# Transformer stack with SSD, attention, conformer layers and top-two experts

A Trainium2 kernel in raw Bass, and a series of changes to it. Each change is traced through the code, then its result is given.

The kernel runs one program per engine, ordered by counting semaphores: `S[...]` between engines, and `fin`, with which an engine waits for its own instruction. The sync engine streams weights through a ring of seven slots; `ready[s]` announces a filled slot and `chunks_used` a consumed one. The dense layers run first, with matmuls into eight PSUM banks that the scalar and vector engines empty. A router then chooses two experts per token, and an expert loop of `n_iter` trips gathers up to 128 tokens through a selection matrix, applies one expert and adds the weighted result into `fe`. The trip count is read from memory, after `router_done`, by each engine that uses it.

## The inputs

The reference program's inputs, by name, type and shape:

~~~text
x: float32 [1, 256, 1024]
meta_tokens: float32 [16, 1024]
norm_pre: float32 [1, 1024]
w_in: float32 [1, 1024, 11312]
conv_w: float32 [1, 4, 3072]
conv_b: float32 [1, 3072]
dt_bias: float32 [1, 32]
a_log: float32 [1, 32]
d_skip: float32 [1, 32]
ssd_norm: float32 [1, 2048]
fgate_bias: float32 [1, 16]
gate_bias: float32 [1, 2048]
w_proj_ssd: float32 [1, 2048, 1024]
w_proj_att: float32 [1, 1024, 1024]
w_out: float32 [1, 1024, 1024]
norm_post: float32 [1, 1024]
p_2: float32 [2, 1, 256, 256]
ln_in_g_2: float32 [1024]
ln_in_b_2: float32 [1024]
w_in_2: float32 [2, 1024, 2560]
b_in_2: float32 [2, 2560]
conv_w_2: float32 [2, 31, 512]
conv_b_2: float32 [2, 512]
conv_ln_g_2: float32 [2, 512]
conv_ln_b_2: float32 [2, 512]
rpb_2: float32 [2, 8, 15, 31]
w_out_2: float32 [2, 1024, 1024]
b_out_2: float32 [2, 1024]
ln1_g_2: float32 [2, 1024]
ln1_b_2: float32 [2, 1024]
ffn_w1_2: float32 [1, 1024, 2816]
ffn_w3_2: float32 [1, 1024, 2816]
ffn_w2_2: float32 [1, 2816, 1024]
w_router_2: float32 [1, 1024, 8]
moe_w1_2: float32 [1, 8, 1024, 3584]
moe_w3_2: float32 [1, 8, 1024, 3584]
moe_w2_2: float32 [1, 8, 3584, 1024]
ple_w_2: float32 [2, 256, 1024]
ple_gate_w_2: float32 [2, 1024, 1024]
ple_gate_b_2: float32 [2, 1024]
ln2_g_2: float32 [2, 1024]
ln2_b_2: float32 [2, 1024]
~~~

## The kernel

This version passes the check below. Parts that the changes do not touch are left out, as marked.

~~~python
from contextlib import ExitStack
import numpy as np
import concourse.bass as bass
from concourse import mybir
ALU = mybir.AluOpType
ACT = mybir.ActivationFunctionType
AX = mybir.AxisListType
F32 = mybir.dt.float32
I32 = mybir.dt.int32
P = 128
D = 1024
KT = D // P
SEQ, META = 256, 16
L = SEQ + META
EPS, LN_EPS = 1e-6, 1e-5
ALPHA = 4.0 ** 0.25
D_SSD, CONV_DIM, H_SSD, GROUPS, STATE, HD = 2048, 3072, 32, 4, 128, 64
GH = H_SSD // GROUPS
CONV_K = 4
H_ATT = 16
CONV_CH, CONV_K2, PAD2 = 512, 31, 15
N_HEADS = 8
GRID_W, WIN_C, ROWS = 64, 16, SEQ // 64
D_FF, D_FFE, N_EXP, D_PLE = 2816, 3584, 8, 256
FF_TILES = D_FF // P
FF_STEPS = FF_TILES // 2
E_STEPS = D_FFE // 512
NEG = -1e30
RING = 7
CHUNK = 2048
E_CHUNKS = 6 * E_STEPS
SECONDS = (2 * SEQ) // (P + 1)
LISTS = N_EXP + SECONDS
L1_CHUNKS = 60
N_DENSE = L1_CHUNKS + 19 + 3 * FF_STEPS + 19
FIRST_SLOT = N_DENSE % RING
C_ID, C_TO, C_ST, C_NEG, C_IOTA, C_WIN, C_TOM = 0, 128, 384, 512, 640, 768, 832
C_ALL = C_TOM + L
V_PRE, V_CW, V_CB, V_SN, V_L = 0, 8, 104, 128, 144
VL_BG, VL_BA, VL_BK, VL_BQ, VL_W, VL_CB, VL_G, VL_B, VL_N = 0, 4, 8, 12, 16, 140, 144, 148, 152
V_RT = V_L + 2 * VL_N
V_SM = V_RT + KT * N_EXP
V_ALL = V_SM + KT * 48
R_B, R_A, R_D, R_ALL = 0, 48, 80, 112
ROWS_OF = {"gate_ssd": 0, "gate_att": 1, "norm_post": 2, "ln_in_g": 3, "ln_in_b": 4,
           "b_out": 0, "ln1_g": 1, "ln1_b": 2, "ple_b": 3, "ln2_g": 4, "ln2_b": 5}
class Count:
    def __init__(self, sem):
        self.sem, self.n = sem, 0
    def on(self, ins, by=1):
        ins.then_inc(self.sem, by)
        self.n += by
        return ins
def build(nc, x, meta, consts, vecs, srow, rows, bv, tbias, pT, w_dense, w_moe, out):
    with ExitStack() as ctx:
        def sb(name, shape, dt=F32):
            return ctx.enter_context(nc.sbuf_tensor(name, shape, dt))
        def sem(name):
            return ctx.enter_context(nc.semaphore(name))
        def count(name):
            return Count(sem(name))
# ... lines 62 to 81 left out
        acsT = sb("acsT", [H_SSD, 2 * P])
        ncT = sb("ncT", [H_ATT, L])
        nmax = sb("nmax", [P, 4])
        rsum = sb("rsum", [P, 2, H_ATT])
        rinv = sb("rinv", [P, 2, H_ATT])
        bst = sb("bst", [P, 2, 2, 6])
        mv = sb("mv", [P, 2, 2])
        rstd = sb("rstd", [P, 2])
        lg = sb("lg", [P, 2, N_EXP])
        oh = sb("oh", [P, 2, 2, N_EXP])
        rt = sb("rt", [P, 2, N_EXP])
        ru = sb("ru", [P, 2, N_EXP])
        v12 = sb("v12", [P, 2, 2])
        vix = sb("vix", [P, 2])
        g12 = sb("g12", [P, 2, 2])
        asg = sb("asg", [P, 2, N_EXP])
        posm = sb("posm", [P, 2, LISTS + 1])
        posx = sb("posx", [P, 2, N_EXP])
        gat = sb("gat", [P, 2, LISTS + 1])
        big = sb("big", [P, 3, N_EXP])
        plan = sb("plan", [P, 1 + SECONDS])
        plan_i = sb("plan_i", [P, 1 + SECONDS], I32)
        arena = sb("arena", [P, 25664])
        def at(off, *shape):
            n = int(np.prod(shape))
            v = arena[:, off:off + n]
            if len(shape) == 2:
                return v.rearrange("p (a b) -> p a b", a=shape[0])
            return v
        uT = at(0, KT, L)
        hn, hnm, junk, hm = at(2176, 2, D), at(4224, D), at(5248, D), at(6272, D)
        xs, xsm = at(2176, 2, D_SSD), at(6272, D_SSD)
        bcT = at(8320, 8, L)
        btk, btm = at(10496, 512), at(11008, 512)
# ... lines 116 to 148 left out
        ps = [ctx.enter_context(nc.psum_tensor(f"bank{b}", [P, 512], F32)) for b in range(8)]
        def many(ap, n, axis=-1):
            axis = axis % (len(ap.shape) + 1)
            a = ap.unsqueeze(axis)
            shape = list(a.shape)
            shape[axis] = n
            return a.to_broadcast(shape)
        TILE_COLS = [slice(META, META + P), slice(META + P, L), slice(0, META)]
        TILE_ROWS = [P, P, META]
# ... lines 158 to 165 left out
        S = {n: count(n) for n in (
            "sq_pre hn_ready uT_ps uT_act uT_dve small_ps small_x small_l small_ready cum_ps cum_ready "
            "cum_exp cum_exp_in wst_ready proj_ps conv_done silu_done xs_ps xs_done "
            "gt_ps gtm_ready s0_ps s1_ps hst_ready abc_ps clamp_done exp_done m_ready yd_ps yo_ps y_done "
            "xst_ready xdt_ready dx_ready z_ps zs_ready u_ready usq_ready un_ready uT2_ps uT2_done "
            "gate_ps gate_in gate_done wps_ps merged1 kq_ps kq_done v_ps v_done za_ps za_done "
            "sc_ps sc_max sc_exp pt_ps pt_done pv_ps o_ready oT_ps oT_done wpa_ps merged2 mT_ps mT_done "
            "wo_ps wo_sq post_done "
            "ln_done hT_ps hT_done p_ps p_act p_dve conv_ready vv_ps vv_done cm_ps cm_done cq_done cv_ps "
            "cn_ready cat_done s_ps s_in s_exp t_ps t_done a_ps a_ready aT_ps aT_done mix_ps mix_done "
            "pg_ps pg_in pg_sig pp_ps ple_done f1_ps f3_ps f_sl f_hid f_out f_added "
            "pow_in pow_done rl_ps r_v r_e r_asg r_pos router_done "
            "m_h1 m_sl m_h3 m_hid m_tr m_hT m_w2 m_sel m_wt m_w m_g m_xga m_xgv m_ya m_yv m_cb m_fe"
        ).split()}
        primed = ("m_sl", "m_hT", "m_ya", "m_hid", "m_fe", "m_yv", "m_w2", "m_cb", "m_tr")
        def prime(eng, *names):
            for name in names:
                S[name].on(eng.nop())
        def wait(eng, name, value):
            if name in primed:
                value = value + 1
            if isinstance(value, int):
                assert value >= 0
                if value == 0:
                    return
            eng.wait_ge(S[name].sem, value)
        block = ctx.enter_context(nc.Block())
        @block.sync
        def _(sp):
            for s in range(RING):
                sp.dma_start(ring[:, s, :], w_dense[s]).then_inc(ready[s], 16)
            turns = N_DENSE // RING
            with sp.Fori(1, turns) as t:
                for s in range(RING):
                    sp.wait_ge(chunks_used.sem, (t - 1) * RING + s + 1)
                    sp.dma_start(ring[:, s, :], w_dense[bass.ds(t * RING + s, 1)].rearrange("a p n -> p (a n)")) \
                        .then_inc(ready[s], 16)
            for c in range(turns * RING, N_DENSE):
                sp.wait_ge(chunks_used.sem, c - RING + 1)
                sp.dma_start(ring[:, c % RING, :], w_dense[c]).then_inc(ready[c % RING], 16)
            def expert(i, e):
                with sp.Fori(0, E_CHUNKS // RING) as t:
                    for k in range(RING):
                        sp.wait_ge(chunks_used.sem, i * E_CHUNKS + t * RING + (N_DENSE - RING + k + 1))
                        s = (FIRST_SLOT + k) % RING
                        sp.dma_start(ring[:, s, :],
                                     w_moe[bass.ds(e * E_CHUNKS + t * RING + k, 1)].rearrange("a p n -> p (a n)")) \
                            .then_inc(ready[s], 16)
            with sp.Fori(0, N_EXP) as e:
                expert(e, e)
            wait(sp, "router_done", 1)
            n = sp.value_load(plan_i[0:1, 0:1], min_val=N_EXP, max_val=LISTS)
            for k in range(SECONDS):
                e = sp.value_load(plan_i[0:1, 1 + k:2 + k], min_val=0, max_val=N_EXP - 1)
                with sp.If(n > N_EXP + k):
                    expert(N_EXP + k, e)
            for j in range(2):
                wait(sp, "ln_done", 2 * 5 - 1 + j)
                sp.dma_start(out[j * P:(j + 1) * P, :], h[:, j, :]).then_inc(stored, 16)
            sp.wait_ge(stored, 32)
        @block.gpsimd
        def _(pool):
            def load_row(name, index, turn=0):
                s = ROWS_OF[name]
                pool.dma_start(row[:, s, :], rows[index:index + 1, :].to_broadcast([P, D])).then_inc(row_in[s], 16)
            for n, name in enumerate(("gate_ssd", "gate_att", "norm_post", "ln_in_g", "ln_in_b")):
                load_row(name, n)
            load_row("ln2_b", 5 + 5)
            def power(ap, n):
                wait(pool, "pow_in", S["pow_done"].n + 1)
                S["pow_done"].on(pool.tensor_tensor(ap, ap, neg_half[:, 0:1].to_broadcast([P, n]), ALU.pow))
            power(rs[:, 0:3], 3)
            wait(pool, "xs_done", 20)
            wait(pool, "wst_ready", 1)
            v4 = "p (r q) -> p r q"
            def weighted(g):
                c, hs = slice(512 * g, 512 * g + 512), slice(GH * g, GH * g + GH)
                wait(pool, "s1_ps", g)
                pool.tensor_tensor(xstm[0:META].rearrange(v4, r=GH), xsm[0:META, c].rearrange(v4, r=GH),
                                   many(wst[0:META, 0, hs], HD), ALU.mult)
                S["xst_ready"].on(pool.tensor_tensor(xst.rearrange(v4, r=GH), xs[:, 0, c].rearrange(v4, r=GH),
                                                     many(wst[:, 1, hs], HD), ALU.mult))
# ... lines 248 to 302 left out
        def _(pe):
            taken, over = [0], [0]
            def chunk():
                c = taken[0]
                taken[0] += 1
                pe.wait_ge(ready[c % RING], 16 * (c // RING + 1))
                return ring[:, c % RING, :]
            def features(n_tiles, bank, src, cols, free, done, after=None):
                for f in range(n_tiles):
                    if f % 2 == 0:
# ... lines 313 to 322 left out
            def give(n):
                over[0] += n
            def mm(out_, lhsT, rhs, start, stop, **more):
                ins = pe.matmul(out_, lhsT, rhs, start=start, stop=stop, **more)
                if not stop and over[0]:
                    chunks_used.on(ins, over[0])
                    over[0] = 0
                return ins
            def half_columns(src_tiles, banks, done, between=None):
                for half in range(2):
                    w = chunk().rearrange("p (k n) -> p k n", k=4)
# ... lines 334 to 341 left out
                    if between and not half:
                        between()
            def rows_out(src, n_k, first_bank, done, wait_k=None):
                for k in range(n_k):
                    if k % 2 == 0:
# ... lines 347 to 373 left out
            def turn(f):
                wait(pe, "silu_done", f + 1)
                wait(pe, "xs_done", max(f - 1, 0))
                src = xsT[:, f % 2, :] if f < 16 else bcT[:, f - 16, :]
                b = ps[4 + f % 2]
# ... lines 379 to 382 left out
            def cumulate():
                wait(pe, "small_ready", 1)
                lf = [dtf[0:TILE_ROWS[t], t, 32:48] for t in range(3)]
                ad = [adt[0:TILE_ROWS[t], t, :] for t in range(3)]
                for j in range(2):
                    pe.matmul(ps[6][:, 32 * j:32 * j + 32], triu, ad[j], start=True, stop=True, skip_group_check=True)
                pe.matmul(ps[6][0:META, 64:96], triu[0:META, 0:META], ad[2], start=True, stop=True,
                          skip_group_check=True)
                pe.matmul(ps[6][:, 96:128], ones[0:META, :], ad[2], start=True, stop=True, skip_group_check=True)
                pe.matmul(ps[6][:, 128:160], ones, ad[0], start=True, stop=True, skip_group_check=True)
                for j in range(2):
                    pe.matmul(ps[7][0:H_SSD, P * j:P * j + P], ad[j], triu, start=True, stop=True,
                              skip_group_check=True)
                pe.matmul(ps[0][0:H_ATT, META + P:L], lf[1], triu, start=True, stop=False, skip_group_check=True)
                pe.matmul(ps[0][0:H_ATT, META:L], lf[0], triu_ones, start=False, stop=False, skip_group_check=True)
                S["cum_ps"].on(pe.matmul(ps[0][0:H_ATT, 0:L], lf[2], meta_ones, start=False, stop=True,
                                         skip_group_check=True))
            def after_xbc(f):
                if f == 4:
                    cumulate()
                if f >= 2 and f - 2 < 20:
                    turn(f - 2)
            features(24, lambda f: 1 + f % 3, uT, (0, L),
                     lambda f: wait(pe, "conv_done", max(f - 2, 0)), S["proj_ps"], after_xbc)
            wait(pe, "conv_done", 24)
            wait(pe, "silu_done", 24)
            wait(pe, "xs_done", 20)
            wait(pe, "cum_ready", 1)
            def turn_u(n):
                wait(pe, "un_ready", n + 1)
                wait(pe, "uT2_done", n)
                for i in range(4):
                    ins = pe.transpose(ps[7][:, i * P:(i + 1) * P], yb[:, n % 2, i * P:(i + 1) * P], ident)
                S["uT2_ps"].on(ins)
            def chunk_decay(g, j):
                wait(pe, "clamp_done", 2 * g + j)
                for r in range(GH):
                    hh = GH * g + r
                    ins = pe.matmul(ps[3 + r // 4][:, (r % 4) * P:(r % 4 + 1) * P],
                                    ident[0:H_SSD, hh:hh + 1].to_broadcast([H_SSD, P]),
                                    acsT[:, j * P:(j + 1) * P], start=True, stop=True, skip_group_check=True)
                S["abc_ps"].on(ins)
# ... lines 425 to 449 left out
                def middle(g=g):
                    chunk_decay(g, 1)
                    ssd_y(g, 0)
                    if g:
                        turn_u(2 * g - 1)
# ... lines 455 to 466 left out
            def kq_free(f):
                if f < 4:
                    wait(pe, "gate_in", 4)
                wait(pe, "kq_done", max(f - 3, 0))
            features(8, lambda f: f % 4, uT, (0, L), kq_free, S["kq_ps"])
            features(8, lambda f: f % 4, uT, (META, L), lambda f: wait(pe, "kq_done", f + 5), S["kq_ps"])
# ... lines 473 to 485 left out
            def klen(j):
                return META + P * (j + 1)
            def scores(u):
                j, hh = divmod(u, H_ATT)
                r, n = slice((hh % 2) * HD, (hh % 2 + 1) * HD), klen(j)
                wait(pe, "sc_exp", max(u - 1, 0))
                b = ps[u % 2]
                pe.matmul(b[:, n - P:n], ident, neg_future, start=True, stop=False, skip_group_check=True)
# ... lines 494 to 497 left out
            def turn_p(u):
                j = u // H_ATT
                wait(pe, "sc_exp", u + 1)
                wait(pe, "pt_done", max(u - 1, 0))
                b, pr = ps[2 + u % 2], prb[:, u % 3, :]
                for i in range(j + 1):
                    pe.transpose(b[:, i * P:(i + 1) * P], pr[:, META + i * P:META + (i + 1) * P], ident)
                S["pt_ps"].on(pe.transpose(b[0:META, 2 * P:3 * P], pr[:, 0:META], ident))
            def weigh(u):
# ... lines 507 to 509 left out
                if u % 8 == 0:
                    wait(pe, "o_ready", max(q - 1, 0))
                o, c = ps[4 + q % 2][:, (hh % 8) * HD:(hh % 8 + 1) * HD], slice(hh * HD, (hh + 1) * HD)
                pe.matmul(o, pTm[0:META, u % 2, :], vm[0:META, c], start=True, stop=False, skip_group_check=True)
# ... lines 514 to 517 left out
            def turn_o(q):
                j, n = divmod(q, 2)
                wait(pe, "o_ready", q + 1)
                wait(pe, "oT_done", q)
                for i in range(4):
                    ins = pe.transpose(ps[6][:, i * P:(i + 1) * P], oy[:, j, n * 512 + i * P:n * 512 + (i + 1) * P],
                                       ident)
                S["oT_ps"].on(ins)
            U = 2 * H_ATT
# ... lines 527 to 548 left out
            def turn_h(n):
                for j in range(2):
                    wait(pe, "ln_done", 2 * n + j + 1)
                    for half in range(2):
                        for i in range(4):
                            c = slice((4 * half + i) * P, (4 * half + i + 1) * P)
                            ins = pe.transpose(ps[2 * j + half][:, i * P:(i + 1) * P], h[:, j, c], ident)
                        S["hT_ps"].on(ins)
            def layer(i):
# ... lines 558 to 561 left out
                def free(f):
                    if f >= 4:
                        if f < 8 or f >= 12:
                            wait(pe, "p_act", 12 * i + (f - 4 if f < 8 else f - 8) + 1)
                        else:
                            wait(pe, "p_dve", 4 * i + f - 8 + 1)
# ... lines 568 to 581 left out
                def scores2(u):
                    j, hh = divmod(u, N_HEADS)
                    r = slice((hh % 2) * HD, (hh % 2 + 1) * HD)
                    wait(pe, "s_in", 16 * i + max(u - 1, 0))
                    S["s_ps"].on(pe.matmul(ps[u % 2][:, 0:SEQ], q2[r, hh // 2, j * P:(j + 1) * P], k2[r, hh // 2, :],
                                           start=True, stop=True))
                def turn2(u):
                    wait(pe, "s_exp", 16 * i + u + 1)
                    wait(pe, "t_done", 16 * i + max(u - 1, 0))
                    for b in range(2):
                        ins = pe.transpose(ps[2 + u % 2][:, b * P:(b + 1) * P], sc2[:, u % 3, b * P:(b + 1) * P],
                                           ident)
                    S["t_ps"].on(ins)
# ... lines 595 to 637 left out
            def hidden(s):
                w1, w3 = (chunk().rearrange("p (k n) -> p k n", k=KT) for _ in range(2))
                for f in (2 * s, 2 * s + 1):
                    for w, b, free, done in ((w1, 0, "f_sl", "f1_ps"), (w3, 2, "f_hid", "f3_ps")):
                        wait(pe, free, max(f - 1, 0))
                        for k in range(KT):
                            ins = mm(ps[b + f % 2][:, 0:SEQ], w[:, k, (f % 2) * P:(f % 2 + 1) * P], hT[:, k, :],
# ... lines 645 to 675 left out
            pe.matmul(ps[1][:, 8:16], ones, asg[:, 0, :], start=False, stop=True, skip_group_check=True)
            pe.matmul(ps[1][:, 16:24], ones, asg[:, 0, :], start=True, stop=False, skip_group_check=True)
            S["r_pos"].on(pe.matmul(ps[1][:, 16:24], ones, asg[:, 1, :], start=False, stop=True,
                                    skip_group_check=True))
            def gather(i):
                wait(pe, "m_sel", i + 1)
                for k in range(KT):
                    for j in range(2):
                        ins = pe.matmul(ps[6 + k // 4][:, (k % 4) * P:(k % 4 + 1) * P], h[:, j, k * P:(k + 1) * P],
                                        sel[:, j, :], start=j == 0, stop=j == 1, skip_group_check=True)
                S["m_g"].on(ins)
            def expert_chunk(i, n):
                s = (N_DENSE + n) % RING
                pe.wait_ge(ready[s], i * (16 * E_CHUNKS // RING) + 16 * ((N_DENSE + n) // RING + 1))
                return ring[:, s, :]
            gather(0)
            wait(pe, "router_done", 1)
            n_iter = pe.value_load(plan_i[0:1, 0:1], min_val=N_EXP, max_val=LISTS)
            prime(pe, "m_w2", "m_cb", "m_tr")
            assert over[0] == 1
            with pe.Fori(0, n_iter) as i:
                n = [0]
                def columns(bank, done):
                    for half in range(2):
                        w = expert_chunk(i, n[0]).rearrange("p (k n) -> p k n", k=4)
                        n[0] += 1
                        for k in range(4):
                            kk = 4 * half + k
                            ins = mm(ps[bank][:, :], xgT[:, kk, :], w[:, k, :], start=kk == 0, stop=kk == KT - 1)
                        if half:
                            S[done].on(ins)
                        give(1)
                def turn_hid(j):
                    wait(pe, "m_hid", i * E_STEPS + j + 1)
                    wait(pe, "m_hT", i * E_STEPS + j)
                    if j == 0:
                        wait(pe, "m_fe", i * 4)
                    for b in range(4):
                        ins = pe.transpose(ps[4][:, b * P:(b + 1) * P], hid[:, b * P:(b + 1) * P], ident)
                    S["m_tr"].on(ins)
                def second(j):
                    wait(pe, "m_hT", i * E_STEPS + j + 1)
                    if j == 0:
                        wait(pe, "m_ya", i * 1)
                        wait(pe, "m_yv", i * 1)
                    for half in range(2):
                        w = expert_chunk(i, n[0]).rearrange("p (k n) -> p k n", k=2)
# ... lines 723 to 733 left out
                for j in range(E_STEPS):
                    wait(pe, "m_sl", i * E_STEPS + j)
                    columns(0, "m_h1")
                    if j == 0:
                        wait(pe, "m_fe", i * 4)
                        for t in range(2):
                            ins = pe.transpose(ps[5][:, t * P:(t + 1) * P], selg[:, t, :], ident)
                        S["m_wt"].on(ins)
                    else:
                        turn_hid(j - 1)
                    wait(pe, "m_hid", i * E_STEPS + j)
                    columns(1, "m_h3")
                    if j:
# ... lines 747 to 749 left out
                second(E_STEPS - 1)
                wait(pe, "m_ya", i + 1)
                wait(pe, "m_yv", i + 1)
                wait(pe, "m_w", i + 1)
                wait(pe, "m_hT", i * E_STEPS + E_STEPS)
                for q in range(4):
                    t, c = divmod(q, 2)
                    if q >= 2:
                        wait(pe, "m_fe", i * 4 + q - 1)
                    S["m_cb"].on(pe.matmul(ps[5 - q % 2][:, :], selT[:, t, :], ysb[:, c * 512:(c + 1) * 512],
                                           start=True, stop=True))
# ... lines 761 to 763 left out
        def _(a):
            def fin(ins):
                act.on(ins)
                a.wait_ge(act.sem, act.n)
# ... lines 768 to 770 left out
            a.dma_start(vec[:, :], vecs).then_inc(ld_vec, 16)
            a.dma_start(sr[:, :], srow.to_broadcast([P, R_ALL])).then_inc(ld_srow, 16)
            a.dma_start(bvr[:, :, :], bv.to_broadcast([P, 2, 512])).then_inc(ld_bv, 16)
            a.wait_ge(dve.sem, 1)
            for t in range(3):
# ... lines 776 to 791 left out
            def cum_exps():
                wait(a, "cum_ready", 1)
                a.activation(eacs[:, :, :], acs[:, 0:2, :], ACT.Exp)
                a.activation(cdec[:, :], tot[:, 1, :], ACT.Exp)
                wait(a, "cum_exp_in", 1)
                S["cum_exp"].on(a.activation(wst[:, :, :], wst[:, :, :], ACT.Exp))
# ... lines 798 to 808 left out
            for f in range(24):
                wait(a, "conv_done", f + 1)
                if f < 16:
                    wait(a, "xs_ps", max(f - 1, 0))
                S["silu_done"].on(a.activation(xsT[:, f % 2, :] if f < 16 else bcT[:, f - 16, :], cacc[:, f % 2, :],
                                               ACT.Silu, bias=vec[:, V_CB + f:V_CB + f + 1]))
# ... lines 815 to 861 left out
            def copy_o(q):
                j, n = divmod(q, 2)
                wait(a, "oT_ps", q + 1)
                S["oT_done"].on(a.activation(yaT[:, 4 * n:4 * n + 4, j * P:(j + 1) * P],
                                             ps[6][:, :].rearrange("p (f n) -> p f n", f=4), ACT.Copy))
            U = 2 * H_ATT
            for u in range(U):
                j, hh = divmod(u, H_ATT)
                n = META + P * (j + 1)
                wait(a, "sc_max", u + 1)
                wait(a, "pt_ps", max(u - 2, 0))
                S["sc_exp"].on(a.activation(prb[:, u % 3, 0:n], ps[u % 2][:, 0:n], ACT.Exp, bias=nmax[:, u % 4:u % 4 + 1],
                                            accum_out=rsum[:, j, hh:hh + 1]))
# ... lines 875 to 887 left out
            def copy_h(n):
                for q in range(4):
                    j, half = divmod(q, 2)
                    wait(a, "hT_ps", 4 * n + q + 1)
                    S["hT_done"].on(a.activation(hT[:, 4 * half:4 * half + 4, j * P:(j + 1) * P],
                                                 ps[q][:, :].rearrange("p (f n) -> p f n", f=4), ACT.Copy))
            def layer(i):
                v0 = V_L + VL_N * i
                copy_h(2 * i)
                for f in range(4):
                    wait(a, "p_ps", 16 * i + f + 1)
                    S["p_act"].on(a.activation(sg[:, f, :], ps[f][:, 0:SEQ], ACT.Sigmoid,
                                               bias=vec[:, v0 + VL_BG + f:v0 + VL_BG + f + 1]))
                for f in range(8):
                    wait(a, "p_ps", 16 * i + 8 + f + 1)
                    dst = k2[:, f, :] if f < 4 else q2[:, f - 4, :]
                    S["p_act"].on(a.activation(dst, ps[f % 4][:, 0:SEQ], ACT.Identity,
                                               bias=vec[:, v0 + VL_BK + f:v0 + VL_BK + f + 1]))
                for u in range(16):
                    j, hh = divmod(u, N_HEADS)
                    wait(a, "s_in", 16 * i + u + 1)
                    S["s_exp"].on(a.activation(sc2[:, u % 3, :], sc2[:, u % 3, :], ACT.Exp,
                                               bias=nmax[:, u % 4:u % 4 + 1], accum_out=rsum[:, j, hh:hh + 1]))
                    if u:
                        copy_t(i, u - 1)
                copy_t(i, 15)
                wait(a, "cm_done", i + 1)
                S["cq_done"].on(a.activation(csq[:, :, :], cc[:, :, :], ACT.Square))
                for j in range(2):
                    wait(a, "aT_ps", 2 * i + j + 1)
                    S["aT_done"].on(a.activation(catT[:, 4:8, j * P:(j + 1) * P],
                                                 ps[2 + j][:, :].rearrange("p (f n) -> p f n", f=4), ACT.Copy))
                wait(a, "cn_ready", i + 1)
                for f in range(4):
                    S["cat_done"].on(a.activation(catT[:, f, :], cc[:, f, :], ACT.Silu,
                                                  bias=vec[:, v0 + VL_B + f:v0 + VL_B + f + 1],
                                                  scale=vec[:, v0 + VL_G + f:v0 + VL_G + f + 1]))
                copy_h(2 * i + 1)
                for q in range(4):
                    j, n = divmod(q, 2)
                    c = slice(n * 512, (n + 1) * 512)
                    wait(a, "pg_in", 4 * i + q + 1)
                    S["pg_sig"].on(a.activation(sge[:, j, c], sge[:, j, c], ACT.Sigmoid))
            def copy_t(i, u):
                wait(a, "t_ps", 16 * i + u + 1)
                wait(a, "a_ps", 16 * i + max(u - 1, 0))
                S["t_done"].on(a.activation(p2T[:, u % 2, :], ps[2 + u % 2][:, 0:SEQ], ACT.Copy))
            layer(0)
            for f in range(FF_TILES):
                wait(a, "f1_ps", f + 1)
                wait(a, "f_hid", max(f - 1, 0))
                S["f_sl"].on(a.activation(slf[:, f % 2, :], ps[f % 2][:, 0:SEQ], ACT.Silu))
            layer(1)
            wait(a, "r_v", 1)
            S["r_e"].on(a.activation(g12[:, 1, :], g12[:, 0, :], ACT.Exp))
            def copy_gathered(i):
                wait(a, "m_g", i + 1)
                S["m_xga"].on(a.activation(xgT[:, 0:4, :], ps[6][:, :].rearrange("p (k n) -> p k n", k=4), ACT.Copy))
            def copy_hid(i, j):
                wait(a, "m_tr", i * E_STEPS + j + 1)
                wait(a, "m_w2", i * E_STEPS + j)
                S["m_hT"].on(a.activation(hidE[:, :, :], ps[4][:, :].rearrange("p (k n) -> p k n", k=4), ACT.Copy))
            copy_gathered(0)
            prime(a, "m_sl", "m_hT", "m_ya")
            wait(a, "router_done", 1)
            n_iter = a.value_load(plan_i[0:1, 0:1], min_val=N_EXP, max_val=LISTS)
            with a.Fori(0, n_iter) as i:
                for j in range(E_STEPS):
                    wait(a, "m_h1", i * E_STEPS + j + 1)
                    wait(a, "m_hid", i * E_STEPS + j)
                    S["m_sl"].on(a.activation(sle, ps[0][:, :], ACT.Silu))
                    if j:
                        copy_hid(i, j - 1)
                copy_hid(i, E_STEPS - 1)
                wait(a, "m_h3", i * E_STEPS + E_STEPS)
                copy_gathered(i + 1)
                wait(a, "m_w2", i * E_STEPS + E_STEPS)
                wait(a, "m_cb", i * 4)
                S["m_ya"].on(a.activation(ysb[:, 0:512], ps[2][:, :], ACT.Copy))
        @block.vector
        def _(v):
            def fin(ins):
                dve.on(ins)
                v.wait_ge(dve.sem, dve.n)
            def inv_sqrt(out_, in_, scale, eps):
                S["pow_in"].on(v.tensor_scalar(out_, in_, scale, eps, ALU.mult, ALU.add))
                wait(v, "pow_done", S["pow_in"].n)
# ... lines 975 to 1000 left out
            def cumulated():
                wait(v, "cum_ps", 1)
                fin(v.tensor_copy(acs[:, 0:2, :], ps[6][:, 0:64].rearrange("p (j n) -> p j n", j=2)))
                fin(v.tensor_copy(acs[0:META, 2, :], ps[6][0:META, 64:96]))
# ... lines 1005 to 1013 left out
            for f in range(24):
                wait(v, "proj_ps", f + 1)
                wait(v, "silu_done", max(f - 1, 0))
                src, dst = ps[1 + f % 3], cacc[:, f % 2, :]
                w = [vec[:, V_CW + 4 * f + k:V_CW + 4 * f + k + 1] for k in range(CONV_K)]
# ... lines 1019 to 1026 left out
            for g in range(GROUPS):
# ... lines 1028 to 1053 left out
                for j in range(2):
                    wait(v, "yo_ps", 2 * g + j + 1)
                    fin(v.tensor_tensor(yt.rearrange(v3, r=GH), ps[6][:, :].rearrange(v3, r=GH),
                                        many(eacs[:, j, hs], HD), ALU.mult))
                    wait(v, "uT2_ps", max(2 * g - 2 + j + 1, 0) if g else 0)
                    S["y_done"].on(v.tensor_tensor(yb[:, j, :], yt, ps[5][:, :], ALU.add))
                    v.wait_ge(S["y_done"].sem, 2 * g + j + 1)
# ... lines 1061 to 1068 left out
            def gate_bias(first, slot, banks):
                v.wait_ge(row_in[slot], 16)
                for q in range(4):
                    n, j = divmod(q, 2)
                    c = slice(n * 512, (n + 1) * 512)
                    wait(v, "gate_ps", first + n + 1)
                    S["gate_in"].on(v.tensor_tensor(gates[:, j, c], ps[banks + q][:, :], row[:, slot, c], ALU.add))
# ... lines 1076 to 1103 left out
            U = 2 * H_ATT
            v.wait_ge(rows_used.sem, 1)
            for u in range(U + 2):
                if u < U:
                    n = META + P * (u // H_ATT + 1)
                    wait(v, "sc_ps", u + 1)
                    wait(v, "sc_exp", max(u - 3, 0))
                    S["sc_max"].on(v.tensor_reduce(nmax[:, u % 4:u % 4 + 1], ps[u % 2][:, 0:n], AX.X, ALU.max,
                                                   negate=True))
                if 1 <= u <= U:
                    w = u - 1
                    j = w // H_ATT
                    wait(v, "pt_ps", w + 1)
                    wait(v, "pv_ps", max(w - 1, 0))
                    b = ps[2 + w % 2]
                    v.tensor_copy(pTx[:, w % 2, 0:P * (j + 1)], b[:, 0:P * (j + 1)])
# ... lines 1120 to 1148 left out
            def row_of(name, n):
                s = ROWS_OF[name]
                v.wait_ge(row_in[s], 16 * n)
                return row[:, s, :]
# ... lines 1153 to 1166 left out
            def layer(i):
# ... lines 1168 to 1203 left out
                for u in range(16):
                    j, hh = divmod(u, N_HEADS)
                    wait(v, "s_ps", 16 * i + u + 1)
                    wait(v, "t_ps", 16 * i + max(u - 2, 0))
                    fin(v.scalar_tensor_tensor(sc2[:, u % 3, :], ps[u % 2][:, 0:SEQ], HD ** -0.5,
                                               tb[:, hh, (2 - 2 * j) * GRID_W:(6 - 2 * j) * GRID_W],
                                               ALU.mult, ALU.add))
                    wait(v, "s_exp", 16 * i + max(u - 3, 0))
                    S["s_in"].on(v.tensor_reduce(nmax[:, u % 4:u % 4 + 1], sc2[:, u % 3, :], AX.X, ALU.max,
                                                 negate=True))
# ... lines 1214 to 1257 left out
            def finish(i):
                for j in range(2):
                    ins = v.scalar_tensor_tensor(pre[:, j, :], h[:, j, :], ALPHA, fe[:, j, :], ALU.mult, ALU.add)
                fin(ins)
                layer_norm(pre, row_of("ln2_g", i + 2), row_of("ln2_b", i + 1))
# ... lines 1263 to 1278 left out
            for t in range(2):
                fin(v.tensor_reduce(v12[:, t, :], lg[:, :, :], AX.X, ALU.max))
                fin(v.tensor_tensor(rt[:, :, :], lg[:, :, :], many(v12[:, t, :], N_EXP), ALU.is_lt))
                fin(v.scalar_tensor_tensor(rt[:, :, :], rt[:, :, :], 100.0, io8, ALU.mult, ALU.add))
                fin(v.tensor_reduce(vix[:, :], rt[:, :, :], AX.X, ALU.min))
                fin(v.tensor_tensor(oh[:, t, :, :], io8, many(vix[:, :], N_EXP), ALU.is_equal))
                if t == 0:
                    fin(v.scalar_tensor_tensor(lg[:, :, :], oh[:, 0, :, :], 3.0 * NEG, lg[:, :, :], ALU.mult, ALU.add))
            S["r_v"].on(v.tensor_tensor(g12[:, 0, :], v12[:, 1, :], v12[:, 0, :], ALU.subtract))
            S["r_asg"].on(v.tensor_tensor(asg[:, :, :], oh[:, 0, :, :], oh[:, 1, :, :], ALU.add))
            wait(v, "r_e", 1)
            fin(v.tensor_scalar(g12[:, 0, :], g12[:, 1, :], 1.0, None, ALU.add))
            fin(v.reciprocal(g12[:, 0, :], g12[:, 0, :]))
            fin(v.tensor_tensor(g12[:, 1, :], g12[:, 1, :], g12[:, 0, :], ALU.mult))
            fin(v.tensor_tensor(rt[:, :, :], oh[:, 0, :, :], many(g12[:, 0, :], N_EXP), ALU.mult))
            fin(v.tensor_tensor(ru[:, :, :], oh[:, 1, :, :], many(g12[:, 1, :], N_EXP), ALU.mult))
            v.tensor_tensor(gat[:, :, 0:8], rt[:, :, :], ru[:, :, :], ALU.add)
            v.memset(gat[:, :, LISTS:LISTS + 1], 0.0)
            fin(v.memset(posm[:, :, LISTS:LISTS + 1], -1.0))
            wait(v, "r_pos", 1)
            fin(v.scalar_tensor_tensor(rt[:, :, :], ps[1][:, 0:16].rearrange("p (j n) -> p j n", j=2), 1000.0,
                                       asg[:, :, :], ALU.add, ALU.mult))
            v.tensor_scalar(posx[:, :, :], rt[:, :, :], -1000.0 - P, None, ALU.add)
            fin(v.tensor_scalar(posm[:, :, 0:8], rt[:, :, :], -1000.0, None, ALU.add))
            def places(i):
                for j in range(2):
                    v.tensor_scalar(sel[:, j, :], iota, posm[:, j, bass.ds(i, 1)], None, ALU.is_equal)
                for j in range(2):
                    ins = v.tensor_scalar(selg[:, j, :], iota, posm[:, j, bass.ds(i, 1)], gat[:, j, bass.ds(i, 1)],
                                          ALU.is_equal, ALU.mult)
                S["m_sel"].on(ins)
            def copy_gathered(i):
                wait(v, "m_g", i + 1)
                S["m_xgv"].on(v.tensor_copy(xgT[:, 4:8, :], ps[7][:, :].rearrange("p (k n) -> p k n", k=4)))
            places(0)
            fin(v.tensor_scalar(big[:, 0, :], ps[1][:, 16:24], float(P), None, ALU.is_gt))
            v.tensor_reduce(plan[:, 0:1], big[:, 0, :], AX.X, ALU.add)
            fin(v.scalar_tensor_tensor(big[:, 1, :], big[:, 0, :], -100.0, iota[:, 0:N_EXP], ALU.mult, ALU.add))
            for k in range(SECONDS):
                fin(v.tensor_reduce(plan[:, 1 + k:2 + k], big[:, 1, :], AX.X, ALU.min))
                fin(v.tensor_tensor(big[:, 2, :], big[:, 1, :], plan[:, 1 + k:2 + k].to_broadcast([P, N_EXP]),
                                    ALU.is_equal))
                v.tensor_tensor(rt[:, :, :], posx[:, :, :], many(big[:, 2, :], 2, 1), ALU.mult)
                fin(v.tensor_tensor(ru[:, :, :], gat[:, :, 0:8], many(big[:, 2, :], 2, 1), ALU.mult))
                c = slice(N_EXP + k, N_EXP + k + 1)
                v.tensor_reduce(posm[:, :, c], rt[:, :, :], AX.X, ALU.add)
                v.tensor_reduce(gat[:, :, c], ru[:, :, :], AX.X, ALU.add)
                fin(v.scalar_tensor_tensor(big[:, 1, :], big[:, 2, :], 1000.0, big[:, 1, :], ALU.mult, ALU.add))
            v.tensor_scalar(plan_i[:, 0:1], plan[:, 0:1], float(N_EXP), None, ALU.add)
            fin(v.tensor_scalar(plan[:, 1:1 + SECONDS], plan[:, 1:1 + SECONDS], 100.0, 0.0, ALU.add, ALU.max))
            S["router_done"].on(v.tensor_scalar(plan_i[:, 1:1 + SECONDS], plan[:, 1:1 + SECONDS],
                                                float(N_EXP - 1), None, ALU.min))
            v.wait_ge(S["router_done"].sem, 1)
            n_iter = v.value_load(plan_i[0:1, 0:1], min_val=N_EXP, max_val=LISTS)
            copy_gathered(0)
            prime(v, "m_hid", "m_fe", "m_yv")
            with v.Fori(0, n_iter) as i:
                for j in range(E_STEPS):
                    wait(v, "m_sl", i * E_STEPS + j + 1)
                    wait(v, "m_h3", i * E_STEPS + j + 1)
                    wait(v, "m_tr", i * E_STEPS + j)
                    S["m_hid"].on(v.tensor_tensor(hid, sle, ps[1][:, :], ALU.mult))
                    if j == 0:
                        wait(v, "m_wt", i + 1)
                        wait(v, "m_cb", i * 4)
                        S["m_w"].on(v.tensor_copy(selT[:, :, :], ps[5][:, 0:2 * P].rearrange("p (j n) -> p j n", j=2)))
                    if j == 1:
                        wait(v, "m_g", i + 1)
                        places(i + 1)
                copy_gathered(i + 1)
                wait(v, "m_w2", i * E_STEPS + E_STEPS)
                S["m_yv"].on(v.tensor_copy(ysb[:, 512:1024], ps[3][:, :]))
                for q in range(4):
                    t, c = divmod(q, 2)
                    wait(v, "m_cb", i * 4 + q + 1)
                    f = fe[:, t, c * 512:(c + 1) * 512]
                    S["m_fe"].on(v.tensor_tensor(f, f, ps[5 - q % 2][:, :], ALU.add))
            wait(v, "m_fe", n_iter * 4)
            finish(1)
def _features(w):
    n = w.shape[1] // 256
    return w.reshape(KT, P, n, 256).transpose(2, 1, 0, 3).reshape(n, P, CHUNK)
def _half_columns(w):
    n = w.shape[1] // 512
    return w.reshape(2, 4, P, n, 512).transpose(3, 0, 2, 1, 4).reshape(2 * n, P, CHUNK)
def _rows(w):
    n = w.shape[0] // 256
    return w.reshape(n, 2, P, D).transpose(0, 2, 1, 3).reshape(n, P, CHUNK)
def _interleave(firsts, seconds):
    order = []
    for s in range(len(firsts)):
        order.append(firsts[s])
        if s:
            order.append(seconds[s - 1])
    return np.concatenate(order + [seconds[-1]], axis=0)
# ... lines 1374 to 1454 left out
def kernel(**inputs):
# ... lines 1456 to 1459 left out
    for name, a in _lay_out(inputs).items():
        a = np.ascontiguousarray(a)
        arrays["in_" + name] = a
        aps.append(nc.dram_tensor("in_" + name, a.shape, mybir.dt.from_np(a.dtype), kind="ExternalInput").ap())
    out = nc.dram_tensor("out_h", (SEQ, D), F32, kind="ExternalOutput").ap()
# ... lines 1465 to 1468 left out
~~~

## The check

Each version is built for the chip and then run in the instruction-level simulator with its race detector on. The run must end, and the outputs must be finite and agree with the reference within bounds. A version can fail by a data race (a PSUM bank conflict among them), a semaphore race, a deadlock, NaN or inf, wrong values, a read of memory that it has not written, or a refusal by the build. The simulator fills memory that was never written with NaN and refuses most reads of bytes that still belong to an earlier tile.

## Change 1, to the kernel above

~~~diff
--- before.py
+++ after.py
@@ -95,12 +95,10 @@
         vix = sb("vix", [P, 2])
         g12 = sb("g12", [P, 2, 2])
         asg = sb("asg", [P, 2, N_EXP])
-        posm = sb("posm", [P, 2, LISTS + 1])
-        posx = sb("posx", [P, 2, N_EXP])
-        gat = sb("gat", [P, 2, LISTS + 1])
-        big = sb("big", [P, 3, N_EXP])
-        plan = sb("plan", [P, 1 + SECONDS])
-        plan_i = sb("plan_i", [P, 1 + SECONDS], I32)
+        posm = sb("posm", [P, 2, 2 * N_EXP + 1])
+        gat = sb("gat", [P, 2, 2 * N_EXP + 1])
+        cnt = sb("cnt", [P, 2])
+        niter = sb("niter", [P, 1], I32)
         arena = sb("arena", [P, 25664])
         def at(off, *shape):
             n = int(np.prod(shape))
@@ -214,11 +212,10 @@
             with sp.Fori(0, N_EXP) as e:
                 expert(e, e)
             wait(sp, "router_done", 1)
-            n = sp.value_load(plan_i[0:1, 0:1], min_val=N_EXP, max_val=LISTS)
-            for k in range(SECONDS):
-                e = sp.value_load(plan_i[0:1, 1 + k:2 + k], min_val=0, max_val=N_EXP - 1)
-                with sp.If(n > N_EXP + k):
-                    expert(N_EXP + k, e)
+            n = sp.value_load(niter[0:1, 0:1], min_val=N_EXP, max_val=2 * N_EXP)
+            with sp.If(n > N_EXP):
+                with sp.Fori(0, N_EXP) as e:
+                    expert(e + N_EXP, e)
             for j in range(2):
                 wait(sp, "ln_done", 2 * 5 - 1 + j)
                 sp.dma_start(out[j * P:(j + 1) * P, :], h[:, j, :]).then_inc(stored, 16)
@@ -688,9 +685,9 @@
                 s = (N_DENSE + n) % RING
                 pe.wait_ge(ready[s], i * (16 * E_CHUNKS // RING) + 16 * ((N_DENSE + n) // RING + 1))
                 return ring[:, s, :]
+            wait(pe, "router_done", 1)
+            n_iter = pe.value_load(niter[0:1, 0:1], min_val=N_EXP, max_val=2 * N_EXP)
             gather(0)
-            wait(pe, "router_done", 1)
-            n_iter = pe.value_load(plan_i[0:1, 0:1], min_val=N_EXP, max_val=LISTS)
             prime(pe, "m_w2", "m_cb", "m_tr")
             assert over[0] == 1
             with pe.Fori(0, n_iter) as i:
@@ -940,6 +937,8 @@
             layer(1)
             wait(a, "r_v", 1)
             S["r_e"].on(a.activation(g12[:, 1, :], g12[:, 0, :], ACT.Exp))
+            wait(a, "router_done", 1)
+            n_iter = a.value_load(niter[0:1, 0:1], min_val=N_EXP, max_val=2 * N_EXP)
             def copy_gathered(i):
                 wait(a, "m_g", i + 1)
                 S["m_xga"].on(a.activation(xgT[:, 0:4, :], ps[6][:, :].rearrange("p (k n) -> p k n", k=4), ACT.Copy))
@@ -949,8 +948,6 @@
                 S["m_hT"].on(a.activation(hidE[:, :, :], ps[4][:, :].rearrange("p (k n) -> p k n", k=4), ACT.Copy))
             copy_gathered(0)
             prime(a, "m_sl", "m_hT", "m_ya")
-            wait(a, "router_done", 1)
-            n_iter = a.value_load(plan_i[0:1, 0:1], min_val=N_EXP, max_val=LISTS)
             with a.Fori(0, n_iter) as i:
                 for j in range(E_STEPS):
                     wait(a, "m_h1", i * E_STEPS + j + 1)
@@ -1292,14 +1289,20 @@
             fin(v.tensor_tensor(g12[:, 1, :], g12[:, 1, :], g12[:, 0, :], ALU.mult))
             fin(v.tensor_tensor(rt[:, :, :], oh[:, 0, :, :], many(g12[:, 0, :], N_EXP), ALU.mult))
             fin(v.tensor_tensor(ru[:, :, :], oh[:, 1, :, :], many(g12[:, 1, :], N_EXP), ALU.mult))
-            v.tensor_tensor(gat[:, :, 0:8], rt[:, :, :], ru[:, :, :], ALU.add)
-            v.memset(gat[:, :, LISTS:LISTS + 1], 0.0)
-            fin(v.memset(posm[:, :, LISTS:LISTS + 1], -1.0))
+            for t in range(2):
+                v.tensor_tensor(gat[:, :, 8 * t:8 * t + 8], rt[:, :, :], ru[:, :, :], ALU.add)
+            v.memset(gat[:, :, 16:17], 0.0)
+            fin(v.memset(posm[:, :, 16:17], -1.0))
             wait(v, "r_pos", 1)
             fin(v.scalar_tensor_tensor(rt[:, :, :], ps[1][:, 0:16].rearrange("p (j n) -> p j n", j=2), 1000.0,
                                        asg[:, :, :], ALU.add, ALU.mult))
-            v.tensor_scalar(posx[:, :, :], rt[:, :, :], -1000.0 - P, None, ALU.add)
-            fin(v.tensor_scalar(posm[:, :, 0:8], rt[:, :, :], -1000.0, None, ALU.add))
+            v.tensor_scalar(posm[:, :, 0:8], rt[:, :, :], -1000.0, None, ALU.add)
+            v.tensor_scalar(posm[:, :, 8:16], rt[:, :, :], -1000.0 - P, None, ALU.add)
+            fin(v.tensor_reduce(cnt[:, 0:1], ps[1][:, 16:24], AX.X, ALU.max))
+            fin(v.tensor_scalar(cnt[:, 1:2], cnt[:, 0:1], float(P), float(N_EXP), ALU.is_gt, ALU.mult))
+            S["router_done"].on(v.tensor_scalar(niter[:, :], cnt[:, 1:2], float(N_EXP), None, ALU.add))
+            v.wait_ge(S["router_done"].sem, 1)
+            n_iter = v.value_load(niter[0:1, 0:1], min_val=N_EXP, max_val=2 * N_EXP)
             def places(i):
                 for j in range(2):
                     v.tensor_scalar(sel[:, j, :], iota, posm[:, j, bass.ds(i, 1)], None, ALU.is_equal)
@@ -1311,25 +1314,6 @@
                 wait(v, "m_g", i + 1)
                 S["m_xgv"].on(v.tensor_copy(xgT[:, 4:8, :], ps[7][:, :].rearrange("p (k n) -> p k n", k=4)))
             places(0)
-            fin(v.tensor_scalar(big[:, 0, :], ps[1][:, 16:24], float(P), None, ALU.is_gt))
-            v.tensor_reduce(plan[:, 0:1], big[:, 0, :], AX.X, ALU.add)
-            fin(v.scalar_tensor_tensor(big[:, 1, :], big[:, 0, :], -100.0, iota[:, 0:N_EXP], ALU.mult, ALU.add))
-            for k in range(SECONDS):
-                fin(v.tensor_reduce(plan[:, 1 + k:2 + k], big[:, 1, :], AX.X, ALU.min))
-                fin(v.tensor_tensor(big[:, 2, :], big[:, 1, :], plan[:, 1 + k:2 + k].to_broadcast([P, N_EXP]),
-                                    ALU.is_equal))
-                v.tensor_tensor(rt[:, :, :], posx[:, :, :], many(big[:, 2, :], 2, 1), ALU.mult)
-                fin(v.tensor_tensor(ru[:, :, :], gat[:, :, 0:8], many(big[:, 2, :], 2, 1), ALU.mult))
-                c = slice(N_EXP + k, N_EXP + k + 1)
-                v.tensor_reduce(posm[:, :, c], rt[:, :, :], AX.X, ALU.add)
-                v.tensor_reduce(gat[:, :, c], ru[:, :, :], AX.X, ALU.add)
-                fin(v.scalar_tensor_tensor(big[:, 1, :], big[:, 2, :], 1000.0, big[:, 1, :], ALU.mult, ALU.add))
-            v.tensor_scalar(plan_i[:, 0:1], plan[:, 0:1], float(N_EXP), None, ALU.add)
-            fin(v.tensor_scalar(plan[:, 1:1 + SECONDS], plan[:, 1:1 + SECONDS], 100.0, 0.0, ALU.add, ALU.max))
-            S["router_done"].on(v.tensor_scalar(plan_i[:, 1:1 + SECONDS], plan[:, 1:1 + SECONDS],
-                                                float(N_EXP - 1), None, ALU.min))
-            v.wait_ge(S["router_done"].sem, 1)
-            n_iter = v.value_load(plan_i[0:1, 0:1], min_val=N_EXP, max_val=LISTS)
             copy_gathered(0)
             prime(v, "m_hid", "m_fe", "m_yv")
             with v.Fori(0, n_iter) as i:
~~~

The change replaces the planned list of overfull experts by a second pass over all eight experts, run when any count exceeds `P`, and moves `router_done` ahead of `places(0)` and `gather(0)`. Two things are to be checked: whether the columns of `posm` and `gat` that `places` reads are written and complete for either `n_iter`, and whether `sp` loads exactly the chunks that the `n_iter` iterations consume.

`places(i)` reads column `i` of `posm` and `gat`. It runs for 0 and then for every `i + 1`, so it reaches column 8 when `n_iter` is 8 and column 16 when it is 16; both tensors now have 17 columns. Columns 0:8, 8:16 and 16:17 are all written ahead of the instruction that raises `router_done`, on a strict FIFO queue, and `v.wait_ge(S["router_done"].sem, 1)` stands before `places(0)`. An expert has at most 256 tokens, so positions less 0 and less `P` cover any count.

`cnt[:, 1:2]` is 0 or 8, so `niter` is 8 or 16. `sp` calls `expert` eight times, and eight more under `n > N_EXP` with index `e + N_EXP` and the weights of `e`, matching columns 8:16. Each call fills every slot six times; PE's `ready` threshold rises by `16 * E_CHUNKS // RING` = 96 per trip, which is six fills.

The earlier waits close no circle: ACT raises `r_e`, and PE raises `r_pos`, before either waits for `router_done`.

Verdict: it passes the check.

Result: the version passed the check.

## Change 2, on top of change 1

~~~diff
--- before.py
+++ after.py
@@ -29,8 +29,6 @@
 RING = 7
 CHUNK = 2048
 E_CHUNKS = 6 * E_STEPS
-SECONDS = (2 * SEQ) // (P + 1)
-LISTS = N_EXP + SECONDS
 L1_CHUNKS = 60
 N_DENSE = L1_CHUNKS + 19 + 3 * FF_STEPS + 19
 FIRST_SLOT = N_DENSE % RING
@@ -175,13 +173,7 @@
             "pow_in pow_done rl_ps r_v r_e r_asg r_pos router_done "
             "m_h1 m_sl m_h3 m_hid m_tr m_hT m_w2 m_sel m_wt m_w m_g m_xga m_xgv m_ya m_yv m_cb m_fe"
         ).split()}
-        primed = ("m_sl", "m_hT", "m_ya", "m_hid", "m_fe", "m_yv", "m_w2", "m_cb", "m_tr")
-        def prime(eng, *names):
-            for name in names:
-                S[name].on(eng.nop())
         def wait(eng, name, value):
-            if name in primed:
-                value = value + 1
             if isinstance(value, int):
                 assert value >= 0
                 if value == 0:
@@ -688,7 +680,6 @@
             wait(pe, "router_done", 1)
             n_iter = pe.value_load(niter[0:1, 0:1], min_val=N_EXP, max_val=2 * N_EXP)
             gather(0)
-            prime(pe, "m_w2", "m_cb", "m_tr")
             assert over[0] == 1
             with pe.Fori(0, n_iter) as i:
                 n = [0]
@@ -947,7 +938,6 @@
                 wait(a, "m_w2", i * E_STEPS + j)
                 S["m_hT"].on(a.activation(hidE[:, :, :], ps[4][:, :].rearrange("p (k n) -> p k n", k=4), ACT.Copy))
             copy_gathered(0)
-            prime(a, "m_sl", "m_hT", "m_ya")
             with a.Fori(0, n_iter) as i:
                 for j in range(E_STEPS):
                     wait(a, "m_h1", i * E_STEPS + j + 1)
@@ -1292,7 +1282,7 @@
             for t in range(2):
                 v.tensor_tensor(gat[:, :, 8 * t:8 * t + 8], rt[:, :, :], ru[:, :, :], ALU.add)
             v.memset(gat[:, :, 16:17], 0.0)
-            fin(v.memset(posm[:, :, 16:17], -1.0))
+            v.memset(posm[:, :, 16:17], -1.0)
             wait(v, "r_pos", 1)
             fin(v.scalar_tensor_tensor(rt[:, :, :], ps[1][:, 0:16].rearrange("p (j n) -> p j n", j=2), 1000.0,
                                        asg[:, :, :], ALU.add, ALU.mult))
@@ -1315,7 +1305,6 @@
                 S["m_xgv"].on(v.tensor_copy(xgT[:, 4:8, :], ps[7][:, :].rearrange("p (k n) -> p k n", k=4)))
             places(0)
             copy_gathered(0)
-            prime(v, "m_hid", "m_fe", "m_yv")
             with v.Fori(0, n_iter) as i:
                 for j in range(E_STEPS):
                     wait(v, "m_sl", i * E_STEPS + j + 1)
~~~

The change removes `prime` and the added one in `wait`, drops the `fin` around the memset of `posm[:, :, 16:17]`, and deletes two constants. Two things are to be checked: whether the waits on formerly primed semaphores that evaluate to zero at `i = 0` are valid and pass, and whether the `gat` additions' reads of `rt` are ordered before the next write of `rt`.

Inside the loops `i` is a register, so `isinstance(value, int)` is false and `wait_ge` is emitted with the expression. At `i = 0`, `i * E_STEPS + j` with `j = 0`, `i * 4` and `i * 1` are all 0, and a semaphore still at 0 satisfies that. The added one and the single `nop` increment cancelled, so every later threshold keeps its meaning.

Both `gat` additions read `rt`. The last `fin` ahead of them is on the product written to `ru`. The two additions and the two memsets now carry no increment, so at that point no semaphore tells that they have finished. The next line waits for `r_pos`, raised by PE after matmuls on `asg`, which the vector engine wrote before the additions. Then `scalar_tensor_tensor` overwrites `rt`, ordered only behind the `ru` product and not behind the second addition's read.

The Trainium skill's VectorE page finds a same-engine read-after-write hazard removed by one intervening op. Here a write follows a read, with two memsets between, and the page does not say what a chip would do. The race detector's rule is broken either way.

Verdict: it fails with a data race.

Result: the version failed with a data race.

~~~text
RaceCondition: Single-core race (core 0)
WRITE(rt) without proper synchronization with prior op READ(rt) which is DVE instruction #888, but this WRITE is only synchronized with DVE instructions through #886.
Prior Instruction I-6649 : DVE TensorTensor out=[dt.float32@gat_set+8:[[34, 128], [17, 2], [1, 8]]] in=[dt.float32@rt_set:[[16, 128], [1, 16]], dt.float32@ru_set:[[16, 128], [1, 16]]] op=AluOpType.add 
Current Instruction I-6653 : DVE TensorScalarPtr wait:S[r_pos]>=1 out=[dt.float32@rt_set:[[16, 128], [1, 16]]] in=[dt.float32@bank1_set:[[512, 128], [1, 16]], 1000, dt.float32@asg_set:[[16, 128], [1, 16]]] op0=AluOpType.add reverse0=False op1=AluOpType.mult reverse1=False apply_transpose=False is_tensor_scalar_addr=False is_scalar_tensor_tensor=True is_tensor_tensor_scan=False negate_second_output=False  update:S[dve_step]++1
~~~

## Change 3, on top of change 1

~~~diff
--- before.py
+++ after.py
@@ -29,8 +29,6 @@
 RING = 7
 CHUNK = 2048
 E_CHUNKS = 6 * E_STEPS
-SECONDS = (2 * SEQ) // (P + 1)
-LISTS = N_EXP + SECONDS
 L1_CHUNKS = 60
 N_DENSE = L1_CHUNKS + 19 + 3 * FF_STEPS + 19
 FIRST_SLOT = N_DENSE % RING
@@ -390,9 +388,9 @@
                 for j in range(2):
                     pe.matmul(ps[7][0:H_SSD, P * j:P * j + P], ad[j], triu, start=True, stop=True,
                               skip_group_check=True)
-                pe.matmul(ps[0][0:H_ATT, META + P:L], lf[1], triu, start=True, stop=False, skip_group_check=True)
+                pe.matmul(ps[0][0:H_ATT, 0:L], lf[2], meta_ones, start=True, stop=False, skip_group_check=True)
                 pe.matmul(ps[0][0:H_ATT, META:L], lf[0], triu_ones, start=False, stop=False, skip_group_check=True)
-                S["cum_ps"].on(pe.matmul(ps[0][0:H_ATT, 0:L], lf[2], meta_ones, start=False, stop=True,
+                S["cum_ps"].on(pe.matmul(ps[0][0:H_ATT, META + P:L], lf[1], triu, start=False, stop=True,
                                          skip_group_check=True))
             def after_xbc(f):
                 if f == 4:
~~~

The change reorders the three matmuls that accumulate into `ps[0][0:H_ATT, 0:L]`, so that the full-width one comes first with `start=True`, and deletes `SECONDS` and `LISTS`. Two things are to be checked: whether each matmul with `start=False` adds to columns written since the starting matmul, and whether `cum_ps`, now on the narrowest matmul, signals that all of `0:L` is complete.

The starting matmul now writes `ps[0][0:H_ATT, 0:L]`, columns 0 to 271 of one bank on 16 partitions. By the Trainium skill's PSUM page a starting matmul clears the written bits of the whole bank on its quadrant and sets those of the columns it writes. The second matmul covers 16 to 271 and the third 144 to 271. Both ranges lie inside 0 to 271, so every element they touch has its bit set and they add. Columns 0:16 receive one term, 16:144 two and 144:272 three, the same terms as in the version it starts from.

`cum_ps` is attached to the third matmul itself. The same page states that matmuls start and complete in program order and that the closing flag has no observable effect. When `cum_ps` reaches 1, the two wider matmuls, and those into `ps[6]` and `ps[7]` ahead of them, have landed. `cumulated` begins with `wait(v, "cum_ps", 1)`, so its reads follow the complete sums.

Verdict: it passes the check.

Result: the version passed the check.

## Change 4, on top of change 3

~~~diff
--- before.py
+++ after.py
@@ -173,13 +173,7 @@
             "pow_in pow_done rl_ps r_v r_e r_asg r_pos router_done "
             "m_h1 m_sl m_h3 m_hid m_tr m_hT m_w2 m_sel m_wt m_w m_g m_xga m_xgv m_ya m_yv m_cb m_fe"
         ).split()}
-        primed = ("m_sl", "m_hT", "m_ya", "m_hid", "m_fe", "m_yv", "m_w2", "m_cb", "m_tr")
-        def prime(eng, *names):
-            for name in names:
-                S[name].on(eng.nop())
         def wait(eng, name, value):
-            if name in primed:
-                value = value + 1
             if isinstance(value, int):
                 assert value >= 0
                 if value == 0:
@@ -686,7 +680,6 @@
             wait(pe, "router_done", 1)
             n_iter = pe.value_load(niter[0:1, 0:1], min_val=N_EXP, max_val=2 * N_EXP)
             gather(0)
-            prime(pe, "m_w2", "m_cb", "m_tr")
             assert over[0] == 1
             with pe.Fori(0, n_iter) as i:
                 n = [0]
@@ -945,7 +938,6 @@
                 wait(a, "m_w2", i * E_STEPS + j)
                 S["m_hT"].on(a.activation(hidE[:, :, :], ps[4][:, :].rearrange("p (k n) -> p k n", k=4), ACT.Copy))
             copy_gathered(0)
-            prime(a, "m_sl", "m_hT", "m_ya")
             with a.Fori(0, n_iter) as i:
                 for j in range(E_STEPS):
                     wait(a, "m_h1", i * E_STEPS + j + 1)
@@ -1313,7 +1305,6 @@
                 S["m_xgv"].on(v.tensor_copy(xgT[:, 4:8, :], ps[7][:, :].rearrange("p (k n) -> p k n", k=4)))
             places(0)
             copy_gathered(0)
-            prime(v, "m_hid", "m_fe", "m_yv")
             with v.Fori(0, n_iter) as i:
                 for j in range(E_STEPS):
                     wait(v, "m_sl", i * E_STEPS + j + 1)
~~~

The change removes the `nop` increments made by `prime` and the matching added one in `wait` for nine semaphores of the expert loop. Two things are to be checked: whether each wait on these semaphores whose register value is zero at `i = 0` is valid and passes, and whether the loop's own increments alone reach every later threshold, including `n_iter * 4` on `m_fe`.

Each `i` comes from `Fori` and is a register, so `wait` skips its integer branch and emits `wait_ge`. In the first trip PE meets 0 on `m_sl`, `m_fe`, `m_hid`, `m_hT`, `m_ya` and `m_yv`, ACT on `m_hid`, `m_w2` and `m_cb`, and the vector engine on `m_tr` and `m_cb`. A count of 0 satisfies 0. PE therefore runs `columns(0, "m_h1")`, ACT raises `m_sl` to 1, PE runs `columns(1, "m_h3")`, and the vector engine raises `m_hid` to 1, which releases `turn_hid(0)`. The first trip starts without a circle.

Before, one `nop` increment met one added to every threshold; removing both leaves each comparison the same. By the Trainium skill's PSUM page an increment on a trailing `nop` is no completion signal, and the waits on `router_done` and `m_g` ahead of the loops stay. `m_sl`, `m_hT` and `m_hid` rise by 7 a trip, `m_ya` and `m_yv` by 1, `m_cb` and `m_fe` by 4. After `n_iter` trips `m_fe` stands at exactly `n_iter * 4`.

Verdict: it passes the check.

Result: the version passed the check.

## Change 5, on top of change 1

This one passes the check and is taken as given; later changes start from it.

~~~diff
--- before.py
+++ after.py
@@ -29,8 +29,6 @@
 RING = 7
 CHUNK = 2048
 E_CHUNKS = 6 * E_STEPS
-SECONDS = (2 * SEQ) // (P + 1)
-LISTS = N_EXP + SECONDS
 L1_CHUNKS = 60
 N_DENSE = L1_CHUNKS + 19 + 3 * FF_STEPS + 19
 FIRST_SLOT = N_DENSE % RING
~~~

## Change 6, on top of change 5

~~~diff
--- before.py
+++ after.py
@@ -1290,7 +1290,7 @@
             for t in range(2):
                 v.tensor_tensor(gat[:, :, 8 * t:8 * t + 8], rt[:, :, :], ru[:, :, :], ALU.add)
             v.memset(gat[:, :, 16:17], 0.0)
-            fin(v.memset(posm[:, :, 16:17], -1.0))
+            v.memset(posm[:, :, 16:17], -1.0)
             wait(v, "r_pos", 1)
             fin(v.scalar_tensor_tensor(rt[:, :, :], ps[1][:, 0:16].rearrange("p (j n) -> p j n", j=2), 1000.0,
                                        asg[:, :, :], ALU.add, ALU.mult))
~~~

The change issues the memset of `posm[:, :, 16:17]` without `fin`, so the vector engine no longer increments and waits on `dve.sem` at that point. Two things are to be checked: whether the memset is complete before `places` reads that column, and whether the `gat` additions' reads of `rt` are ordered before the `scalar_tensor_tensor` that overwrites `rt`.

Column 16 of `posm` is read only by `places(16)`, after the sixteenth trip has begun. Between the memset and any call of `places` stand three instructions under `fin` and then `v.wait_ge(S["router_done"].sem, 1)`. They follow the memset on a strict FIFO queue, so their completion covers it. This place holds.

The vector engine computes `ru` under `fin`, then issues in turn the addition into `gat[:, :, 0:8]`, the addition into `gat[:, :, 8:16]`, and two memsets. Both additions read `rt`. None of the four instructions raises a semaphore now. The wait on `r_pos` concerns PE, whose matmuls read `asg`, written before the additions. The following `scalar_tensor_tensor` writes all of `rt` while the engine's last wait on itself reaches no further than the `ru` product. The second addition's read of `rt` and this write have no semaphore between them: an unsynchronized overwrite under the race detector.

Whether a chip, with two memsets between, would spoil the addition is not settled by the code; the check's rule is broken either way.

Verdict: it fails with a data race.

Result: the version failed with a data race.

~~~text
RaceCondition: Single-core race (core 0)
WRITE(rt) without proper synchronization with prior op READ(rt) which is DVE instruction #888, but this WRITE is only synchronized with DVE instructions through #886.
Prior Instruction I-6663 : DVE TensorTensor out=[dt.float32@gat_set+8:[[34, 128], [17, 2], [1, 8]]] in=[dt.float32@rt_set:[[16, 128], [1, 16]], dt.float32@ru_set:[[16, 128], [1, 16]]] op=AluOpType.add 
Current Instruction I-6667 : DVE TensorScalarPtr wait:S[r_pos]>=1 out=[dt.float32@rt_set:[[16, 128], [1, 16]]] in=[dt.float32@bank1_set:[[512, 128], [1, 16]], 1000, dt.float32@asg_set:[[16, 128], [1, 16]]] op0=AluOpType.add reverse0=False op1=AluOpType.mult reverse1=False apply_transpose=False is_tensor_scalar_addr=False is_scalar_tensor_tensor=True is_tensor_tensor_scan=False negate_second_output=False  update:S[dve_step]++1
~~~

## Change 7, on top of change 5

~~~diff
--- before.py
+++ after.py
@@ -173,13 +173,7 @@
             "pow_in pow_done rl_ps r_v r_e r_asg r_pos router_done "
             "m_h1 m_sl m_h3 m_hid m_tr m_hT m_w2 m_sel m_wt m_w m_g m_xga m_xgv m_ya m_yv m_cb m_fe"
         ).split()}
-        primed = ("m_sl", "m_hT", "m_ya", "m_hid", "m_fe", "m_yv", "m_w2", "m_cb", "m_tr")
-        def prime(eng, *names):
-            for name in names:
-                S[name].on(eng.nop())
         def wait(eng, name, value):
-            if name in primed:
-                value = value + 1
             if isinstance(value, int):
                 assert value >= 0
                 if value == 0:
@@ -686,7 +680,6 @@
             wait(pe, "router_done", 1)
             n_iter = pe.value_load(niter[0:1, 0:1], min_val=N_EXP, max_val=2 * N_EXP)
             gather(0)
-            prime(pe, "m_w2", "m_cb", "m_tr")
             assert over[0] == 1
             with pe.Fori(0, n_iter) as i:
                 n = [0]
@@ -945,7 +938,6 @@
                 wait(a, "m_w2", i * E_STEPS + j)
                 S["m_hT"].on(a.activation(hidE[:, :, :], ps[4][:, :].rearrange("p (k n) -> p k n", k=4), ACT.Copy))
             copy_gathered(0)
-            prime(a, "m_sl", "m_hT", "m_ya")
             with a.Fori(0, n_iter) as i:
                 for j in range(E_STEPS):
                     wait(a, "m_h1", i * E_STEPS + j + 1)
@@ -1313,7 +1305,6 @@
                 S["m_xgv"].on(v.tensor_copy(xgT[:, 4:8, :], ps[7][:, :].rearrange("p (k n) -> p k n", k=4)))
             places(0)
             copy_gathered(0)
-            prime(v, "m_hid", "m_fe", "m_yv")
             with v.Fori(0, n_iter) as i:
                 for j in range(E_STEPS):
                     wait(v, "m_sl", i * E_STEPS + j + 1)
~~~

The change deletes `primed` and `prime`, with the initial `nop` increments on three engines, and makes `wait` use its value unshifted. Two things are to be checked: whether the final wait on `m_fe` and the loop's later waits match the increments made by the loop alone, and whether each wait on these semaphores with a register value of zero in the first iteration is valid and passes.

The vector engine raises `m_fe` once for each `q` in `range(4)`, so four times a trip and 32 or 64 times in all, which is what `wait(v, "m_fe", n_iter * 4)` asks before `finish(1)` reads `fe`. Inside a trip PE waits for `i * 4 + q - 1` at `q` 2 and 3, that is `4i + 1` and `4i + 2`: the additions of `q` 0 and 1, which emptied banks 5 and 4. PE raises `m_cb` four times, matching `i * 4 + q + 1`. ACT raises `m_sl` and `m_hT` seven times, and the vector engine `m_hid` seven times. For all nine names the lost increment and the lost added one cancel.

In the first trip the values `i * E_STEPS + j` at `j = 0`, `i * 4` and `i * 1` are registers holding 0. `wait` hands them to `wait_ge`, where 0 is at least 0. The banks and buffers that these waits guard have no earlier trip's contents to protect. The waits on `router_done` and `m_g` ahead of the loops stay, so the removal takes away no ordering that the loops need.

Verdict: it passes the check.

Result: the version passed the check.
